# A change to a kernel

A Trainium2 kernel in raw Bass. Each change is traced through the code before it is run; then its result is given, and at the end why.

## The inputs

From the reference program:

~~~python
D_MODEL = 1024
BATCH = 1
SEQ = 256
DEPTH = 2
GRID_W = 64
CTX_LEN = 256
EPS = 1e-6
ROPE_BASE = 10000.0
ATTN_BLOCK = 128
A_HEADS = 4
A_DK = 128
A_DV = 128
A_WIDTH = A_HEADS * A_DK
HGRN_CHUNK = 16
B_HEADS = 4
B_HALF = 64
B_DV = 2 * B_HALF
B_WIDTH = B_HEADS * B_DV
EVEN_IN = 5 * A_WIDTH + 3 * B_WIDTH
C_HEADS = 16
C_KV_HEADS = 4
C_HEAD_DIM = 64
C_WINDOW = 128
ODD_IN = (C_HEADS + 2 * C_KV_HEADS) * C_HEAD_DIM
N_EXPERTS = 16
N_GROUPS = 4
EXPERTS_PER_GROUP = N_EXPERTS // N_GROUPS
TOP_K = 2
D_EXPERT = 1024
MOE_BLOCK = 128
N_EVEN = (DEPTH + 1) // 2
N_ODD = DEPTH // 2
F32 = jnp.float32
DEPTH_2 = 1
F_GROUP_W = 128
F_WIDTH = D_MODEL // 2
F_GROUPS = F_WIDTH // F_GROUP_W
D_INNER = (3 * D_MODEL) // 2
SSD_HEAD_DIM = 64
SSD_HEADS = D_INNER // SSD_HEAD_DIM
SSD_GROUPS = 4
D_STATE = 128
CONV_W = 3
CHUNK = 128
CONV_CH = D_INNER + 2 * SSD_GROUPS * D_STATE
N_BRANCH = 2
P_IN = F_WIDTH + D_INNER + CONV_CH + 2 * SSD_HEADS + N_BRANCH * D_MODEL
EC_FACTOR = 2
def setup_inputs(seed=0):
    out = dict(first_inputs(seed))
    for name, value in second_inputs(seed + 1).items():
        if name != "x":
            out[name + "_2"] = value
    return out
def setup_inputs(seed=0):
    import zlib
    import numpy as np
    out = dict(_drawn_inputs(seed))
    spreads = {}
    factors = {'hgrn_lb_logits': 3.872,
     'hgrn_onorm_g': 3.215,
     'swa_sink': 8.0,
     'norm_ffn_post_2': 4.029,
     'd_skip_2': 2.953}
    for name, (base, spread) in spreads.items():
        noise = np.random.default_rng([zlib.crc32(name.encode()), seed]).standard_normal(out[name].shape)
        drawn = base * np.exp(spread * noise) if base else spread * noise
        out[name] = __import__('jax').numpy.asarray(drawn.astype(out[name].dtype))
    for name, factor in factors.items():
        out[name] = (out[name] * factor).astype(out[name].dtype)
    return out
~~~

## The kernel

This version passes the check below. Parts that the changes do not touch are left out, as marked.

~~~python
import math
import numpy as np
import concourse.bass as bass
from concourse import mybir
P = 128
D = 1024
NS = 5
SLOT = 8 * 512
F32 = mybir.dt.float32
U32 = mybir.dt.uint32
I32 = mybir.dt.int32
F32R = mybir.dt.float32r
ALU = mybir.AluOpType
ACT = mybir.ActivationFunctionType
AX = mybir.AxisListType
# ... lines 16 to 18 left out
C_ID, C_LE, C_LT, C_GE, C_COS, C_SIN, C_ROT, C_NF, C_NB = 0, 128, 256, 384, 512, 768, 1024, 1152, 1280
# ... lines 20 to 76 left out
        self.sem, self.base, self.step = sem, base, step
# ... lines 78 to 82 left out
    def new(self, name, by, step=1):
        idle = self.idle.setdefault(by, [])
        if idle:
            sem, base = idle.pop(0)
        else:
            self.made += 1
            sem, base = self.nc.alloc_semaphore(f"{name}_{self.made}"), 0
        sig = Sig(sem, base, step)
        sig.by = by
        return sig
    def retire(self, total, *sigs):
        for s in sigs:
            self.idle[s.by].append((s.sem, s.base + s.step * total))
class Steps:
    def __init__(self, eng, sem):
        self.eng, self.sem, self.n = eng, sem, 0
    def add(self, ins):
        ins.then_inc(self.sem, 1)
        self.n += 1
    @property
    def now(self):
        return self.sem, self.n
    def settle(self, ins):
        self.add(ins)
        self.eng.wait_ge(self.sem, self.n)
# ... lines 108 to 110 left out
        self.slot, self.use, self.prev, self.order, self.count = [], [], [], [], {"pe": 0, "dve": 0}
    def add(self, key, src, by, k=8, width=512):
        self.at[key] = len(self.rows)
        self.rows.append((src, by, k, width))
        self.order.append(self.count[by])
        self.count[by] += 1
# ... lines 117 to 135 left out
def program(nc, I, out):
    pe, dve, act, pool, sp = nc.tensor, nc.vector, nc.scalar, nc.gpsimd, nc.sync
    S = Signals(nc)
    vs = Steps(dve, nc.alloc_semaphore("vector_step"))
# ... lines 140 to 161 left out
    X = fixed("X", 4 * D).rearrange("p (c d) -> p c d", c=4)
    MOD = fixed("MOD", D, parts=12)
    KC = fixed("KC", C_KEEP + 3)[:, 0:C_KEEP]
# ... lines 165 to 174 left out
    ident = KC[:, C_ID:C_ID + P]
    PS = nc.alloc_psum_tensor("PS", [P, 4096], F32)[:, :]
    def bank(i, n=1):
        return PS[:, i * 512:(i + n) * 512]
    def room(name, words, at, dt=F32, parts=P):
        assert at + words <= ROOM, (name, at + words)
        return tile(name, words, A0 + at, dt, parts)
    def chunked(a, c):
        return a.rearrange("p (c n) -> p c n", c=c)
# ... lines 184 to 192 left out
    def mm(o, l, r, start, stop, **kw):
        return pe.matmul(o, l, r, start=start, stop=stop, **kw)
    W = Pieces()
# ... lines 196 to 268 left out
        s, (_, _, k, width) = W.slot[n], W.rows[n]
# ... lines 270 to 292 left out
    def sync_pieces(start, end):
        for n in range(start, end):
            src, by, k, width = W.rows[n]
# ... lines 296 to 300 left out
            dst, _ = piece(next_key[n])
            sp.dma_start(dst, src).then_inc(landed(n)[0], 16)
    next_key = {n: key for key, n in W.at.items()}
    class Cut:
# ... lines 305 to 322 left out
        def vector(self, i):
            if i >= self.n:
                return
            w, _ = self.weights(i)
# ... lines 327 to 361 left out
    def two(a):
        return a.rearrange("p (c t) -> p c t", c=2)
    def of_chunk(parts, c):
        return tuple((lambda k, a=a: a[:, k, c * P:(c + 1) * P]) for a in parts)
    def normed(chunks, shift, scale, H, HT, rs, squares, there=()):
        n = len(chunks)
        groups = [r for r in range(2) if any(c // 2 == r for c in chunks)]
        squared, rooted, odd = S.new("squared", "act"), S.new("rooted", "act"), S.new("odd_turned", "act")
        meant, made, even = S.new("meant", "dve"), S.new("made", "dve"), S.new("even_turned", "dve")
        spread, turned = S.new("spread", "pe"), S.new("turned", "pe")
# ... lines 372 to 435 left out
    def small(n):
        small_top[0] += n
        return column(small_top[0] - n, n)
# ... lines 439 to 445 left out
    MODS = []
    for tag, half, bias, gains, dst, js in (
            ("ada0", 0, I["ada_b"][0], ((2, I["norm_mix_g"][0]), (8, I["norm_ffn_g"][0])), None, range(2)),
            ("ada0", 0, I["ada_b"][0], ((2, I["norm_mix_g"][0]), (8, I["norm_ffn_g"][0])), M0, range(2, 6)),
            ("ada1", 0, I["ada_b"][1], ((2, I["norm_mix_g"][1]), (8, I["norm_ffn_g"][1])), M1, range(6)),
            ("ada2", 1, I["b_mod_2"][0], ((2, I["norm_mix_pre_2"][0]), (4, I["norm_mix_post_2"][0]),
                                          (8, I["norm_ffn_pre_2"][0]), (10, I["norm_ffn_post_2"][0])), M2, range(6))):
# ... lines 453 to 465 left out
    def mod_gpsimd(u):
        _, _, bias, gains, _, _, h = MODS[u]
        _, GB, br = mod_tiles(u)
# ... lines 469 to 479 left out
    def mod_tensor(u):
        tag, half, _, _, _, js, h = MODS[u]
        sums, _, br = mod_tiles(u)
# ... lines 483 to 500 left out
    def mod_vector(u):
        tag, _, _, _, dst, js, h = MODS[u]
        sums, GB, _ = mod_tiles(u)
        for _ in js:
# ... lines 505 to 512 left out
    def mod_scalar(u):
        _, _, _, _, dst, js, h = MODS[u]
        _, GB, _ = mod_tiles(u)
        for _ in js:
# ... lines 517 to 521 left out
        for _ in g:
# ... lines 523 to 710 left out
    def level_tiles(d, c):
        _, _, ee, kk, qq, _, _, _ = hgrn_tiles[d]
# ... lines 713 to 737 left out
            ins.then_inc(R["summed"].sem, 1)
# ... lines 739 to 805 left out
    def hgrn_scalar(d):
# ... lines 807 to 809 left out
        for step, c in enumerate(chunk_order(d)):
            es, _ = level_tiles(d, c)
# ... lines 812 to 824 left out
                    ins.then_inc(R["exped"].sem, 1)
# ... lines 826 to 838 left out
    def hgrn_tensor(d):
        kt_, cum, ee, kk, qq, A_, tA, Sf = hgrn_tiles[d]
        S_, R = h4(Sf), recur[d]
        for step, c in enumerate(chunk_order(d)):
            Qf = Q[:, c, :, :].rearrange("p h t -> p (h t)")
            _, ws = level_tiles(d, c)
# ... lines 845 to 861 left out
                    last.then_inc(R["scored"].sem, 1)
# ... lines 863 to 951 left out
    rope_t = room("rope", 256, 9216)
# ... lines 953 to 959 left out
    gate_used, lam_summed, raw = S.new("gate_used", "dve"), S.new("lambda_summed", "dve"), S.new("raw_taken", "dve")
    roped, rope_made = S.new("roped", "dve"), S.new("rope_made", "pe")
    cutB = Cut(in_units[1], 16, cut_bufs)
    NZ = XROWS // P
# ... lines 964 to 992 left out
    def project_b_vector():
        def rope(dst, i, b):
# ... lines 995 to 1037 left out
    def project_b_tensor():
        def rope(src, i, b):
# ... lines 1040 to 1068 left out
    YC = chunked(room("YC", 2048, 2048), 4)
    Pm = [[room("weights", 512, 12032 + 2048 * m + 512 * i) for i in range(4)] for m in range(2)]
    aT = [room("weights_T", 512, 16128 + 512 * i) for i in range(2)]
    small_top[0] = 392
    sts = [small(8) for _ in range(4)]
    ss = small(16)
    scored, maxed = S.new("scored", "pe"), S.new("maxed", "dve")
    exped, mixed = S.new("exped", "act"), S.new("mixed", "dve")
    turned, valued = S.new("turned", "pe"), S.new("valued", "pe")
    even_taken, odd_taken, y_taken = S.new("even_taken", "dve"), S.new("odd_taken", "act"), S.new("y_taken", "dve")
# ... lines 1079 to 1081 left out
    def staggered(n, *stages):
        for i in range(n + len(stages) - 1):
            for k, stage in enumerate(stages):
                if stage and 0 <= i - k < n:
                    stage(i - k)
    def diff_tensor():
        def scores(u):
            qi, h = divmod(u, 4)
            k0, nk = keys_of(qi)
            if u > 1:
                pe.wait_ge(*exped(u - 2))
            for m in range(2):
                pr = slice(64 * m, 64 * m + 64)
                mm(bank(2 * (u % 2) + m)[:, 0:nk], QA[pr, h, qi * P:(qi + 1) * P], KA[pr, h, k0:k0 + nk],
                   True, True).then_inc(scored.sem, 1)
        def turn(u):
# ... lines 1098 to 1100 left out
            if u > 1:
                pe.wait_ge(*(even_taken, odd_taken)[u % 2](u // 2 - 1))
            for j in range(nk // P):
                last = pe.transpose(b[:, j * P:(j + 1) * P], Pm[0][u % 4][:, j * P:(j + 1) * P], ident)
            last.then_inc(turned.sem, 1)
        def values(u):
            qi, h = divmod(u, 4)
            k0, nk = keys_of(qi)
            pe.wait_ge(*(even_taken, odd_taken)[u % 2](u // 2))
            if h == 0 and qi > 1:
                pe.wait_ge(*y_taken(qi - 2))
# ... lines 1112 to 1114 left out
            last.then_inc(valued.sem, 1)
        staggered(16, scores, None, None, turn, values)
    def diff_scalar():
        def exps(u):
            nk, st = keys_of(u // 4)[1], sts[u % 4]
            act.wait_ge(*maxed(u))
            for m in range(2):
                ins = act.activation(Pm[m][u % 4][:, 0:nk], bank(2 * (u % 2) + m)[:, 0:nk], ACT.Exp,
                                     bias=st[:, m:m + 1], scale=0.125, accum_out=st[:, 2 + m:3 + m])
            ins.then_inc(exped.sem, 1)
        def take(u):
            nk = keys_of(u // 4)[1]
            if u % 2:
                act.wait_ge(*turned(u))
                if u > 1:
                    act.wait_ge(*valued(u - 2))
                act.copy(aT[1][:, 0:nk], bank(5)[:, 0:nk]).then_inc(odd_taken.sem, 1)
# ... lines 1132 to 1134 left out
    def diff_vector():
        def maxima(u):
            nk, st = keys_of(u // 4)[1], sts[u % 4]
            if u > 3:
                dve.wait_ge(*turned(u - 4))
            for m in range(2):
                dve.wait_ge(*scored(2 * u + m))
                vs.add(dve.tensor_reduce(st[:, m:m + 1], bank(2 * (u % 2) + m)[:, 0:nk], AX.X, ALU.max))
            dve.wait_ge(*vs.now)
            dve.tensor_scalar(st[:, 0:2], st[:, 0:2], -0.125, None, ALU.mult).then_inc(maxed.sem, 1)
        def mix(u):
            nk, st = keys_of(u // 4)[1], sts[u % 4]
            a0, a1 = (Pm[m][u % 4][:, 0:nk] for m in range(2))
            dve.wait_ge(*exped(u))
# ... lines 1149 to 1152 left out
        def take(u):
            nk = keys_of(u // 4)[1]
            if u % 2 == 0:
                dve.wait_ge(*turned(u))
                if u > 1:
                    dve.wait_ge(*valued(u - 2))
                dve.tensor_copy(aT[0][:, 0:nk], bank(4)[:, 0:nk]).then_inc(even_taken.sem, 1)
        def keep(u):
            if u % 4 == 3:
                dve.wait_ge(*valued(u))
                dve.tensor_copy(YB[:, u // 4, :], bank(6 + u // 4 % 2)).then_inc(y_taken.sem, 1)
        dve.wait_ge(*sub_in(0))
        staggered(16, maxima, None, mix, take, keep)
        dve.wait_ge(*y_taken(3))
        for c in allc:
            vs.add(dve.tensor_tensor(Pm[0][c], YB[:, c, :], YB[:, c, :], ALU.mult))
        dve.wait_ge(*vs.now)
        for c in allc:
            vs.add(dve.tensor_reduce(ss[:, 4 * c:4 * c + 4], h4(Pm[0][c]), AX.X, ALU.add))
        dve.wait_ge(*vs.now)
# ... lines 1173 to 1196 left out
    added, gained = S.new("added", "dve"), S.new("gained", "dve")
    x_squared = S.new("x_squared", "act")
# ... lines 1199 to 1217 left out
    def wo_scalar():
        for t in range(8):
            c, j = t // 2, 4 * (t % 2)
            act.wait_ge(*y_turned(t))
            act.copy(YP_[0][:, j:j + 4, c * P:(c + 1) * P], chunked(bank(t), 4)).then_inc(y_high.sem, 1)
        for i in range(8):
            cutW.scalar(i)
        for c in allc:
            act.wait_ge(*gained(4 + c))
            if c:
                act.wait_ge(*x_squared(c - 1))
            act.activation(SQ, X[:, c, :], ACT.Square, accum_out=XS[:, c:c + 1]).then_inc(x_squared.sem, 1)
    def wo_vector():
# ... lines 1231 to 1241 left out
        for h in range(2):
# ... lines 1243 to 1247 left out
            for c in allc:
                k = 4 * h + c
                if k > 1:
                    dve.wait_ge(*gained(k - 2))
                dve.tensor_tensor(branch[c % 2], bank(k), gate_rows[c // 2][:, sl], ALU.mult).then_inc(added.sem, 1)
                dve.wait_ge(*added(k))
                dve.tensor_tensor(X[:, c, sl], X[:, c, sl], branch[c % 2], ALU.add).then_inc(gained.sem, 1)
# ... lines 1255 to 1264 left out
    def routed(layer, chunks, BL, zeroed, resume):
# ... lines 1266 to 1411 left out
        class Blocks:
# ... lines 1413 to 1442 left out
            def unit(self, i):
                m, j = divmod(i, 24)
                w, there, _ = self[m, "gud"[j // 8], j // 4 % 2]
# ... lines 1446 to 1456 left out
        def wide_turn_tensor(B, t, src):
# ... lines 1458 to 1461 left out
            last.then_inc(B.turned.sem, 1)
        def wide_turn_scalar(B, t, dst, j):
            act.wait_ge(*B.turned(t))
            act.copy(dst[0][:, j:j + 4, :], chunked(bank(6 + t % 2), 4)).then_inc(B.high.sem, 1)
# ... lines 1466 to 1516 left out
        def wide_out_scalar(B, m):
# ... lines 1518 to 1520 left out
            act.copy(yo[m % 2][:, 512:1024], bank(5)).then_inc(B.y[1].sem, 1)
# ... lines 1522 to 1616 left out
        def narrow_in_tensor(B, m):
# ... lines 1618 to 1620 left out
            for i in range(8):
                last = pe.transpose(bank(4)[:, i * 64:(i + 1) * 64], xe[m % 2][0:64, i * P:(i + 1) * P], ident[0:64, 0:64])
            last.then_inc(B.x_turned.sem, 1)
        def narrow_in_scalar(B, m):
            act.wait_ge(*B.x_turned(m))
            act.copy(xeT[m % 2], chunked(bank(4), 8)).then_inc(B.x_taken.sem, 1)
        def narrow_pair(B, m, mt, T, b):
            for part in range(2):
                w, there, _ = B[m, mt, part]
# ... lines 1630 to 1635 left out
        def narrow_tensor(B, m):
# ... lines 1637 to 1649 left out
            for j in range(4):
                last = pe.transpose(bank(5)[:, j * P:(j + 1) * P], hid[i][:, j * P:(j + 1) * P], ident)
# ... lines 1652 to 1681 left out
        def fetch(m):
            if m > 1:
                pool.wait_ge(*(B.turned(B.turn_of(m - 2, "x") + 1) if wide else B.x_turned(m - 2)))
# ... lines 1685 to 1721 left out
        def more_sync(m):
            expert = nc.sync.value_load(OE[0:1, m:m + 1], min_val=0, max_val=15)
            if m > 1:
                sp.wait_ge(*(B2.turned(B2.turn_of(m - 2, "x") + 1) if wide else B2.x_turned(m - 2)))
# ... lines 1726 to 1773 left out
        if wide:
            S.retire(64, B.turned, B.high, B.low)
# ... lines 1776 to 1778 left out
        R = [room("row", D, D * i) for i in range(2 * nch)]
        fg = room("final_g", D, 8192)
# ... lines 1781 to 1785 left out
        gained, x_squared = S.new("gained", "dve"), S.new("x_squared", "act")
        def combine_gpsimd():
# ... lines 1788 to 1794 left out
            if layer:
                pool.dma_start(fg, to_all(I["final_norm_g"], D)).then_inc(fg_in.sem, 16)
            pool.wait_ge(*gate_spread(len(groups) - 1))
            pool.dma_start(MOD, (M1, M2)[layer]).then_inc(mod_in2.sem, 16)
        def combine_tensor():
            for r in groups:
                for h in range(2):
                    last = mm(bank(2 * r + h), ident[0:12, 10 + r:11 + r].to_broadcast([12, P]),
                              MOD[:, h * 512:h * 512 + 512], True, True)
                last.then_inc(gate_spread.sem, 1)
        def combine_scalar():
            for i in range(nch):
                act.wait_ge(*row_in[i](1))
                act.mul(R[2 * i + 1], R[2 * i + 1], wk[1][:, i:i + 1]).then_inc(scaled.sem, 1)
            for i, c in enumerate(chunks):
                act.wait_ge(*gained(i))
                if i:
                    act.wait_ge(*x_squared(i - 1))
                act.activation(SQ, X[:, c, :], ACT.Square, accum_out=XS[:, c:c + 1]).then_inc(x_squared.sem, 1)
        def combine_vector():
            for i, c in enumerate(chunks):
# ... lines 1816 to 1820 left out
                dve.tensor_tensor(X[:, c, :], X[:, c, :], a, ALU.add).then_inc(gained.sem, 1)
# ... lines 1822 to 1824 left out
        combine_vector()
        sp.wait_ge(*row_in[0 if layer else nch - 1](1))
        sync_pieces(*resume)
        for eng in (pe, act, dve):
            meet(eng)
        S.retire(2, *row_in)
        S.retire(len(groups), gate_spread)
        S.retire(nch, scaled, gained, x_squared)
        return mod_in2(0), fg_in(0) if layer else None, fg
    mod_there, _, _ = routed(0, allc, P, xp_zero(2 * NZ - 17), (end0, end0 + 10))
    HT = chunked(room("HT", 8 * 512, 0), 8)
    H = chunked(room("H", 4 * D, 4096), 4)
# ... lines 1837 to 1851 stand in the diff
    norm1 = normed(allc, 0, 2, H, HT, XS, None, there=(mod_there,))
    def qkv_done(u):
        return consumed(W.at["qkv", u // 4 if u < 8 else 2]) if u in (3, 7, 15) else projected(u - (u > 3) - (u > 7))
    def qkv_dst(u):
        return QC[:, u, :] if u < 8 else KK[:, u - 8, :] if u < 12 else VC[:, u - 12, :]
    def qkv_gpsimd():
        after_meeting(pool, met[pe].n)
        pool.dma_start(swa, two(I["consts"][:, C_SWA:C_SWA + 1024])).then_inc(swa_in.sem, 16)
        pool.dma_start(sink, to_all(I["swa_sink"][0], 16)).then_inc(sink_in.sem, 16)
    def qkv_tensor():
        def rope(r):
            pe.wait_ge(*raw(r))
            if r > 3:
                pe.wait_ge(*roped(r - 4))
            mm(bank(4 + r % 4)[:, 0:256], KC[:, C_ROT:C_ROT + P], qkv_dst(r)[:, 0:256], True, True).then_inc(rope_made.sem, 1)
        for s in norm1.ready:
            pe.wait_ge(*s)
        for u in range(16):
# ... lines 1870 to 1872 left out
            if u > 3:
                pe.wait_ge(*raw(u - 4))
            b = bank(u % 4)
            for half in range(2 if 8 <= u < 12 else 1):
                for c in range(8):
                    if u < 8:
                        last = mm(b[:, 0:256], w[:, c, u % 4 * P:(u % 4 + 1) * P], HT[:, c, 0:256], c == 0, c == 7)
                    elif u < 12:
                        last = mm(b[64 * half:64 * half + 64, :], w[:, c, 64 * (u - 8):64 * (u - 7)], HT[:, c, :], c == 0, c == 7)
                    else:
                        last = mm(b[:, 0:256], HT[:, c, (u - 12) * P:(u - 11) * P], w[:, c, 256:512], c == 0, c == 7)
            last.then_inc(used.sem if u in (3, 7, 15) else projected.sem, 1)
            if 0 < u < 13:
                rope(u - 1)
# ... lines 1887 to 1893 stand in the diff
            dve.wait_ge(*rope_made(r))
            if r:
                dve.wait_ge(*roped(r - 1))
            vs.add(dve.tensor_tensor(rope_t, bank(4 + r % 4)[:, 0:256], KC[:, C_SIN:C_SIN + 256], ALU.mult))
            vs.settle(dve.tensor_tensor(a, a, KC[:, C_COS:C_COS + 256], ALU.mult))
            dve.tensor_tensor(a, a, rope_t, ALU.add).then_inc(roped.sem, 1)
    qkv_gpsimd()
    norm1.tensor()
    norm1.scalar()
    norm1.vector()
    qkv_tensor()
    qkv_scalar()
    qkv_vector()
    for eng in (pe, act, dve):
        meet(eng)
# ... lines 1909 to 2017 stand in the diff
            for c in xc:
                for k in range(8):
# ... lines 2020 to 2037 stand in the diff
        for h in range(2):
            sl = slice(h * 512, h * 512 + 512)
            for c in xc:
                k = 2 * h + c
                dve.wait_ge(*(consumed(W.at["owo", h]) if c else projected(h)))
                if k > 1:
                    dve.wait_ge(*gained(k - 2))
                dve.tensor_tensor(branch[c], bank(4 * (1 - h) + c), gate_row[:, sl], ALU.mult).then_inc(added.sem, 1)
                dve.wait_ge(*added(k))
                dve.tensor_tensor(X[:, c, sl], X[:, c, sl], branch[c], ALU.add).then_inc(gained.sem, 1)
    owo_tensor()
    owo_scalar()
# ... lines 2050 to 2057 stand in the diff
    def second_inputs_gpsimd():
        after_meeting(pool, met[pe].n)
        pool.dma_start(X[:, 2:4, :], I["ctx_2"][0].rearrange("(c p) d -> p c d", p=P)).then_inc(x2_in.sem, 16)
        pool.dma_start(cwr[0:60, :], I["conv_w_2"][0].rearrange("k (c p) -> (k c) p", p=P)).then_inc(cw_in.sem, 16)
        pool.dma_start(cwr[60:80, :], I["conv_b_2"][0].rearrange("(c p) -> c p", p=P)).then_inc(cw_in.sem, 16)
        pool.dma_start(dtb, to_all(I["dt_bias_2"][0].rearrange("a b -> (a b)"), 48)).then_inc(ssd_in.sem, 16)
        pool.dma_start(alog, to_all(I["a_log_2"][0].rearrange("a b -> (a b)"), 48)).then_inc(ssd_in.sem, 16)
        pool.dma_start(dsk, to_all(I["d_skip_2"][0], 24)).then_inc(ssd_in.sem, 16)
    def wide_ring_sync():
        for i in range(3):
            wide_slots[5 + i] = room("ring", SLOT, ROOM - (3 - i) * SLOT)
        after_meeting(sp, met[pe].n)
        sync_pieces(end0 + 2 * NS, end1)
# ... lines 2071 to 2075 left out
    def last_norm_vector():
        dve.tensor_scalar(XS[:, 0:2], XS[:, 0:2], 1.0 / D, EPS, ALU.mult, ALU.add).then_inc(last_scaled.sem, 1)
        dve.wait_ge(*last_rooted(0))
        vs.settle(dve.reciprocal(XS[:, 0:2], XS[:, 0:2]))
        dve.wait_ge(*fg_there)
        for c in xc:
            dve.scalar_tensor_tensor(out=X[:, c, :], in0=X[:, c, :], scalar=XS[:, c:c + 1], in1=fg,
# ... lines 2083 to 2090 left out
    H = chunked(room("H", 4 * D, 4096), 4)
# ... lines 2092 to 2099 left out
    rs2 = small(8)
    DT, U, DA, AC, NA, EA, WS, ET = (small(192) for _ in range(8))
# ... lines 2102 to 2110 left out
    even_taken, odd_taken = S.new("even_taken", "dve"), S.new("odd_taken", "act")
# ... lines 2112 to 2117 left out
    def conv_tensor():
# ... lines 2119 to 2128 left out
        def turn(ch):
            if ch < 16:
                pe.wait_ge(*conv_silu(ch))
                if ch > 1:
                    pe.wait_ge(*(even_taken, odd_taken)[ch % 2](ch // 2 - 1))
                for c in allc:
                    last = pe.transpose(bank(4 + ch % 2)[:, c * P:(c + 1) * P], conv_dst(ch)[:, c * P:(c + 1) * P], ident)
                last.then_inc(conv_turned.sem, 1)
        def sums(ch):
            if ch == 0:
                pe.wait_ge(*dt_made(0))
                for d in range(2):
                    tri = KC[:, (C_LE, C_GE)[d]:(C_LE, C_GE)[d] + P]
                    mm(v4(bank(6)[:, 0:192])[:, :, 24 * d:24 * d + 24], tri, v4(DA)[:, :, 24 * d:24 * d + 24], True, True)
                mm(bank(6)[:, 192:384], ones, DA, True, True).then_inc(sums_made.sem, 1)
# ... lines 2144 to 2146 left out
        pe.transpose(bank(6)[:, 0:80], cwr[0:80, :], ident[0:80, 0:80]).then_inc(cw_turned.sem, 1)
# ... lines 2148 to 2153 left out
        staggered(20, convolve, None, turn, sums)
    def conv_scalar():
        def scale(ch):
# ... lines 2157 to 2160 left out
            act.activation(cv[ch % 4][:, 0:T], bank(ch % 4)[:, 0:T], ACT.Identity, bias=cw[:, 60 + ch:61 + ch],
# ... lines 2162 to 2166 left out
        def take(ch):
            if ch < 16 and ch % 2:
                act.wait_ge(*conv_turned(ch))
                act.copy(turn_dst(ch), chunked(bank(5), 4)).then_inc(odd_taken.sem, 1)
        def sums(ch):
            if ch == 0:
                act.wait_ge(*sums_taken(0))
                act.activation(ET, bank(6)[:, 192:384], ACT.Exp)
                act.activation(WS, WS, ACT.Exp)
                act.activation(EA, AC, ACT.Exp).then_inc(sums_exped.sem, 1)
        act.wait_ge(*dt_negated(0))
        acts.settle(act.activation(U, U, ACT.Exp))
        act.activation(U, U, ACT.Ln, bias=1.0)
        act.activation(alog, alog, ACT.Exp).then_inc(dt_exped.sem, 1)
        act.wait_ge(*cw_taken(0))
        staggered(20, scale, silu, take, sums)
    def conv_vector():
        def mix(ch):
# ... lines 2185 to 2193 left out
            dve.wait_ge(*vs.now)
# ... lines 2195 to 2198 left out
        def take(ch):
            if ch < 16 and ch % 2 == 0:
                dve.wait_ge(*conv_turned(ch))
                dve.tensor_copy(turn_dst(ch), chunked(bank(4), 4)).then_inc(even_taken.sem, 1)
        def sums(ch):
            if ch == 0:
                dve.wait_ge(*sums_made(0))
                vs.settle(dve.tensor_copy(AC, bank(6)[:, 0:192]))
                dve.tensor_tensor(WS, bank(6)[:, 192:384], AC, ALU.subtract).then_inc(sums_taken.sem, 1)
                dve.wait_ge(*sums_exped(0))
                dve.tensor_tensor(WS, WS, DT, ALU.mult)
                vs.settle(dve.tensor_scalar(NA, AC, -1.0, None, ALU.mult))
# ... lines 2211 to 2214 left out
        vs.settle(dve.tensor_tensor(v4(DT), v4(bank(7)[:, 0:192]), dtb.unsqueeze(1).to_broadcast([P, 4, 48]), ALU.add))
# ... lines 2216 to 2221 left out
        dve.tensor_tensor(v4(DA), v4(DT), alog.unsqueeze(1).to_broadcast([P, 4, 48]), ALU.mult).then_inc(dt_made.sem, 1)
        staggered(20, mix, None, take, sums)
# ... lines 2224 to 2236 left out
    S.retire(8, even_taken, odd_taken)
    def heads(a):
        return a.rearrange("p (h d) -> p h d", d=64)
    def by_head(a, c, d, g):
        return a[:, c * 48 + d * 24 + 6 * g:c * 48 + d * 24 + 6 * g + 6].unsqueeze(2).to_broadcast([P, 6, 64])
# ... lines 2242 to 2259 left out
    def states_vector():
        n, made_by = 0, []
        for k, (way, d, c, first) in enumerate(STATES):
            b = bank(4 * (k % 2), 4)
            if way == "to":
                if n > 1:
                    dve.wait_ge(*op_made(made_by[n - 2]))
                dve.tensor_tensor(heads(XWs[n % 2]), heads(XH[:, c, :]),
                                  WS[:, c * 48 + d * 24:c * 48 + d * 24 + 24].unsqueeze(2).to_broadcast([P, 24, 64]),
# ... lines 2269 to 2280 left out
                if not first:
                    dve.wait_ge(*vs.now)
# ... lines 2283 to 2311 left out
    def within_tensor(c):
        def decays(u):
# ... lines 2314 to 2316 left out
            for hh in range(2):
                for d in range(2):
                    o = bank(v % 3)[:, (hh * 2 + d) * P:(hh * 2 + d + 1) * P]
                    col = c * 48 + d * 24 + 2 * u + hh
                    mm(o, DA[:, col:col + 1].to_broadcast([P, P]), KC[:, (C_LE, C_GE)[d]:(C_LE, C_GE)[d] + P], True, False)
                    last = mm(o, ident, KC[:, (C_NF, C_NB)[d]:(C_NF, C_NB)[d] + P], False, True)
# ... lines 2323 to 2338 left out
        staggered(12, decays, None, None, products)
    def within_scalar(c):
        for u in range(12):
# ... lines 2342 to 2345 left out
            for hh in range(2):
                for d in range(2):
                    col = c * 48 + d * 24 + 2 * u + hh
                    sl = slice((hh * 2 + d) * P, (hh * 2 + d + 1) * P)
                    ins = act.activation(decay[v % 3][:, sl], bank(v % 3)[:, sl], ACT.Exp, bias=NA[:, col:col + 1])
            ins.then_inc(decay_exped.sem, 1)
    def within_vector(c):
        def weigh(u):
# ... lines 2354 to 2361 left out
            dve.wait_ge(*vs.now)
# ... lines 2363 to 2367 left out
            dve.wait_ge(*vs.now)
            dve.tensor_tensor(two(ww), two(ww), CB[:, u // 3 * P:(u // 3 + 1) * P].unsqueeze(1).to_broadcast([P, 2, P]),
                              ALU.mult).then_inc(weighed.sem, 1)
        def add(u):
            g = u // 3
            if u % 3 == 2:
                y = Y2[:, c, g * 384:(g + 1) * 384]
                dve.wait_ge(*y_made(12 * c + u))
                dve.tensor_tensor(y, y, bank(4 + g % 2)[:, 0:384], ALU.add).then_inc(y_added.sem, 1)
# ... lines 2377 to 2382 left out
        vs.settle(dve.tensor_tensor(heads(xd), heads(XH[:, c, :]), dsk.unsqueeze(2).to_broadcast([P, 24, 64]), ALU.mult))
        vs.settle(dve.tensor_tensor(Y2[:, c, :], Y2[:, c, :], xd, ALU.add))
        staggered(12, weigh, None, add)
# ... lines 2386 to 2397 left out
    dft, bgt = room("dft", 1280, 17408), room("gate_bias", 2 * D, 18688, parts=1)
    small_top[0] = 0
    rs = small(8)
# ... lines 2401 to 2404 left out
    even_taken, odd_taken = S.new("even_taken", "dve"), S.new("odd_taken", "act")
# ... lines 2406 to 2411 left out
    def z_tensor():
# ... lines 2413 to 2419 left out
        for c in xc:
            pe.wait_ge(*y_normed(c))
            for j in range(3):
                t = 3 * c + j
                for i in range(4):
                    k = 4 * j + i
                    last = pe.transpose(bank(t)[:, i * P:(i + 1) * P], Y2[:, c, k * P:(k + 1) * P], ident)
# ... lines 2427 to 2430 left out
    def z_scalar():
# ... lines 2432 to 2437 left out
        for c in xc:
# ... lines 2439 to 2441 left out
            act.activation(junk, Y2[:, c, :], ACT.Square, accum_out=rs[:, c:c + 1]).then_inc(y_squared.sem, 1)
        act.wait_ge(*y_scaled(0))
        act.activation(rs[:, 0:2], rs[:, 0:2], ACT.Sqrt).then_inc(y_rooted.sem, 1)
        for t in (1, 3, 5):
            act.wait_ge(*y_turned(t))
            act.copy(y_turn_dst(t), chunked(bank(t), 4)).then_inc(odd_taken.sem, 1)
    def z_vector():
# ... lines 2449 to 2461 left out
        for t in (0, 2, 4):
            dve.wait_ge(*y_turned(t))
            dve.tensor_copy(y_turn_dst(t), chunked(bank(t), 4)).then_inc(even_taken.sem, 1)
# ... lines 2465 to 2480 left out
    even_taken, odd_taken = S.new("even_taken", "dve"), S.new("odd_taken", "act")
# ... lines 2482 to 2543 left out
    def branch_scalar():
        for k in range(1, 18, 2):
            act.wait_ge(*branch_made(k))
            act.copy(BRANCH_DST[k], branch_bank(k)[:, 0:branch_width(k)]).then_inc(odd_taken.sem, 1)
    def branch_vector():
        for k in range(0, 18, 2):
            dve.wait_ge(*branch_made(k))
            dve.tensor_copy(BRANCH_DST[k], branch_bank(k)[:, 0:branch_width(k)]).then_inc(even_taken.sem, 1)
# ... lines 2552 to 2564 left out
    even_taken, odd_taken = S.new("even_taken", "dve"), S.new("odd_taken", "act")
    y_squared, y_scaled, y_rooted = S.new("y_squared", "act"), S.new("y_scaled", "dve"), S.new("y_rooted", "act")
    gained, x_squared = S.new("gained", "dve"), S.new("x_squared", "act")
    def gate_tensor():
# ... lines 2569 to 2585 left out
        pe.wait_ge(*even_taken(1))
        pe.wait_ge(*odd_taken(1))
# ... lines 2588 to 2597 left out
    def gate_scalar():
# ... lines 2599 to 2604 left out
        for t in (1, 3):
            act.wait_ge(*m_turned(t))
            act.copy(MT[:, 4:8, t // 2 * P:(t // 2 + 1) * P], chunked(bank(t), 4)).then_inc(odd_taken.sem, 1)
        for h in range(2):
            act.wait_ge(*consumed(W.at["wout", h]))
            act.copy(SB[:, 1, h * 512:h * 512 + 512], bank(5 + 2 * h)).then_inc(odd_taken.sem, 1)
        for c in xc:
            act.wait_ge(*((even_taken, odd_taken)[c](3)))
            if c:
                act.wait_ge(*y_squared(0))
            act.activation(junk, SB[:, c, :], ACT.Square, accum_out=rs[:, c:c + 1]).then_inc(y_squared.sem, 1)
        act.wait_ge(*y_scaled(0))
        act.activation(rs[:, 0:2], rs[:, 0:2], ACT.Sqrt).then_inc(y_rooted.sem, 1)
        for c in xc:
            act.wait_ge(*gained(c))
            if c:
                act.wait_ge(*x_squared(0))
            act.activation(SQ, X[:, c, :], ACT.Square, accum_out=XS[:, c:c + 1]).then_inc(x_squared.sem, 1)
    def gate_vector():
# ... lines 2624 to 2635 left out
        for t in (0, 2):
            dve.wait_ge(*m_turned(t))
            dve.tensor_copy(MT[:, 0:4, t // 2 * P:(t // 2 + 1) * P], chunked(bank(t), 4)).then_inc(even_taken.sem, 1)
        for h in range(2):
            dve.wait_ge(*out_made(h))
            dve.tensor_copy(SB[:, 0, h * 512:h * 512 + 512], bank(4 + 2 * h)).then_inc(even_taken.sem, 1)
        dve.wait_ge(*y_squared(1))
        dve.tensor_scalar(rs[:, 0:2], rs[:, 0:2], 1.0 / D, EPS, ALU.mult, ALU.add).then_inc(y_scaled.sem, 1)
# ... lines 2644 to 2646 left out
        for c in xc:
            vs.settle(dve.scalar_tensor_tensor(out=SB[:, c, :], in0=SB[:, c, :], scalar=rs[:, c:c + 1], in1=bank(0, 2),
                                               op0=ALU.mult, op1=ALU.mult))
            dve.tensor_tensor(X[:, c, :], X[:, c, :], SB[:, c, :], ALU.add).then_inc(gained.sem, 1)
# ... lines 2651 to 2680 left out
    even_taken, odd_taken = S.new("even_taken", "dve"), S.new("odd_taken", "act")
# ... lines 2682 to 2690 left out
    def choice_tensor():
# ... lines 2692 to 2711 left out
        for c in xc:
            pe.wait_ge(*(even_taken, odd_taken)[c](0))
# ... lines 2714 to 2716 left out
    def choice_scalar():
        act.wait_ge(*shifted(0))
        act.activation(af, af, ACT.Exp).then_inc(af_exped.sem, 1)
        for k in (1, 3, 5, 7):
            act.wait_ge(*xe_made(k))
            act.copy(XE[:, k, :], bank(k)).then_inc(odd_taken.sem, 1)
        act.wait_ge(*sw_turned(1))
        act.copy(SWT[:, :, P:2 * P], chunked(bank(1), 4)).then_inc(odd_taken.sem, 1)
    def choice_vector():
# ... lines 2726 to 2728 left out
        dve.tensor_tensor(a3, a3, rm.unsqueeze(2).to_broadcast([P, 2, 16]), ALU.subtract).then_inc(shifted.sem, 1)
# ... lines 2730 to 2732 left out
        dve.tensor_tensor(a3, a3, rm.unsqueeze(2).to_broadcast([P, 2, 16]), ALU.mult).then_inc(af_made.sem, 1)
# ... lines 2734 to 2752 left out
        for k in (0, 2, 4, 6):
            dve.wait_ge(*xe_made(k))
            dve.tensor_copy(XE[:, k, :], bank(k)).then_inc(even_taken.sem, 1)
        dve.wait_ge(*sw_turned(0))
        dve.tensor_copy(SWT[:, :, 0:P], chunked(bank(0), 4)).then_inc(even_taken.sem, 1)
# ... lines 2758 to 2772 left out
    ye_taken, summed = S.new("ye_taken", "act"), S.new("tokens_summed", "pe")
    even_taken, odd_taken, gate_spread = S.new("even_taken", "dve"), S.new("odd_taken", "act"), S.new("gate_spread", "pe")
    f_squared, f_scaled, f_rooted = S.new("f_squared", "act"), S.new("f_scaled", "dve"), S.new("f_rooted", "act")
    finished, out_stored = S.new("finished", "dve"), S.new("out_stored", "act_q", 16)
    def experts_tensor():
# ... lines 2778 to 2813 left out
        last.then_inc(summed.sem, 1)
# ... lines 2815 to 2817 left out
    def experts_scalar():
        for g in range(4):
# ... lines 2820 to 2822 left out
            for h in range(2):
                act.wait_ge(*consumed(W.at[2, 4 * g + 3, "d", 1]))
                act.copy(YE[:, g, h * 512:h * 512 + 512], bank(4 + h)).then_inc(ye_taken.sem, 1)
        act.wait_ge(*summed(0))
        for c in xc:
            act.copy(F2[:, c, 512:1024], bank(2 + c)).then_inc(odd_taken.sem, 1)
# ... lines 2829 to 2885 left out
~~~

## The check

Each version is built for the chip and then run in the instruction-level simulator with its race detector on. The run must end, and the outputs must be finite and agree with the reference within bounds. A version can fail by a data race, a semaphore race, a deadlock, NaN or inf, wrong values, a read of memory that it has not written, or a refusal by the build. The simulator fills memory that was never written with NaN and refuses most reads of bytes that still belong to an earlier tile. The race detector takes semaphore waits and drains, with what follows from them, as order. Queue order serves between TensorE's matmuls and transposes, except in the row-tile case below; on another engine it does not order a compute instruction's write after an earlier compute instruction's read, whatever the distance. It also counts as data races, when nothing orders them, two engines on one PSUM bank and 32-partition quadrant, reads included; two matmuls from different row tiles of one tiling mode into one bank and quadrant; and two Pool instructions in which different Q7 cores both read or both write the same 16 partitions, the cores being counted from each operand's start partition. A wait on an engine's compute instruction covers its earlier compute instructions. Most reads of SBUF or PSUM bytes last written under another tensor's name are refused, padding included.

## Change 1, to the kernel above

~~~diff
--- before.py
+++ after.py
@@ -1837,15 +1837,15 @@
     QC = chunked(room("QC", 2048, 4096), 8)
     KK = chunked(room("KK", 2048, 6144), 4)
     VC = chunked(room("VC", 1024, 8192), 4)
-    YC = chunked(room("YC", 2 * D, 9216), 2)
+    YT1 = chunked(room("YT1", 8 * 256, 9216), 8)
     swa = two(room("window", 1024, 11264))
     Sx = [room("weights", 512, 12288 + 512 * i) for i in range(4)]
-    aT = [room("weights_T", 512, 14336 + 512 * i) for i in range(2)]
-    rope_t = room("rope", 256, 15360)
+    aT = [[room("weights_T", 512, 14336 + 2048 * i + 512 * j) for j in range(4)] for i in range(2)]
+    diag = [room("shares", P, 18432 + P * i) for i in range(4)]
+    rope_t = room("rope", 256, 18944)
     small_top[0] = 0
     sink = small(16)
     sts = [small(4) for _ in range(4)]
-    rr = [small(16) for _ in range(2)]
     swa_in, sink_in = S.new("window_in", "pool_q", 16), S.new("sink_in", "pool_q", 16)
     projected, rope_made = S.new("projected", "pe"), S.new("rope_made", "pe")
     raw, roped = S.new("raw", "act"), S.new("roped", "dve")
@@ -1887,7 +1887,10 @@
     def qkv_scalar():
         for u in range(16):
             act.wait_ge(*qkv_done(u))
-            act.copy(qkv_dst(u), bank(u % 4)[:, 0:512 if 8 <= u < 12 else 256]).then_inc(raw.sem, 1)
+            if u < 8:
+                act.mul(qkv_dst(u), bank(u % 4)[:, 0:256], 0.125).then_inc(raw.sem, 1)
+            else:
+                act.copy(qkv_dst(u), bank(u % 4)[:, 0:512 if u < 12 else 256]).then_inc(raw.sem, 1)
     def qkv_vector():
         for r in range(12):
             a = qkv_dst(r)[:, 0:256]
@@ -1909,109 +1912,111 @@
     S.retire(13, projected)
     S.retire(12, rope_made, roped)
     S.retire(16, raw)
-    scored, biased, exped = S.new("scored", "pe"), S.new("biased", "dve"), S.new("exped", "act")
-    turned, valued = S.new("turned", "pe"), S.new("valued", "pe")
-    even_taken, odd_taken, y_taken = S.new("even_taken", "dve"), S.new("odd_taken", "act"), S.new("y_taken", "dve")
+    scored, masked, biased, exped = (S.new(n, by) for n, by in (("scored", "pe"), ("masked", "dve"), ("biased", "dve"), ("exped", "act")))
+    summed, turned, valued = S.new("summed", "dve"), S.new("turned", "pe"), S.new("valued", "pe")
+    even_taken, odd_taken, y_taken = S.new("even_taken", "dve"), S.new("odd_taken", "act"), S.new("y_taken", "act")
+    def head_of(u):
+        return u // 16, u % 16, u // 4
+    def value_bank(g):
+        return bank(7)[:, 256 * (g % 2):256 * (g % 2) + 256]
     def window_tensor():
         def scores(u):
-            qi, h = divmod(u, 16)
+            qi, h, g = head_of(u)
             pr = slice(64 * (h % 2), 64 * (h % 2) + 64)
-            if u > 3:
-                pe.wait_ge(*biased(u - 4))
-            mm(bank(u % 4), QC[pr, h // 2, qi * P:(qi + 1) * P], KK[pr, h // 4, :], True, True).then_inc(scored.sem, 1)
+            if u > 2:
+                pe.wait_ge(*exped(u - 3))
+            mm(bank(u % 3), QC[pr, h // 2, qi * P:(qi + 1) * P], KK[pr, h // 4, :], True, True).then_inc(scored.sem, 1)
         def turn(u):
-            b = bank(4 + u % 2)
-            pe.wait_ge(*exped(u))
-            if u > 1:
-                pe.wait_ge(*(even_taken, odd_taken)[u % 2](u // 2 - 1))
+            qi, h, g = head_of(u)
+            pe.wait_ge(*summed(u))
             for j in range(4):
-                last = pe.transpose(b[:, j * P:(j + 1) * P], Sx[u % 4][:, j * P:(j + 1) * P], ident)
+                if g and h % 4 == 0:
+                    pe.wait_ge(*(even_taken, odd_taken)[j % 2](2 * g - 2 + j // 2))
+                last = mm(bank(3 + j)[:, h % 4 * P:(h % 4 + 1) * P], Sx[u % 4][:, j * P:(j + 1) * P], diag[u % 4], True, True)
             last.then_inc(turned.sem, 1)
         def values(u):
-            h = u % 16
-            o8 = h % 8 * 64
-            pe.wait_ge(*(even_taken, odd_taken)[u % 2](u // 2))
-            if h % 8 == 0 and u > 8:
-                pe.wait_ge(*y_taken(u // 8 - 2))
-            for j in range(4):
-                last = mm(bank(6 + u // 8 % 2)[:, o8:o8 + 64], aT[u % 2][:, j * P:(j + 1) * P],
-                          VC[:, j, 64 * (h // 4):64 * (h // 4) + 64], j == 0, j == 3)
-            last.then_inc(valued.sem, 1)
+            qi, h, g = head_of(u)
+            if h % 4 == 3:
+                if g > 1:
+                    pe.wait_ge(*y_taken(g - 2))
+                for j in range(4):
+                    pe.wait_ge(*(even_taken, odd_taken)[j % 2](2 * g + j // 2))
+                    for odd in range(2):
+                        last = mm(value_bank(g)[64 * odd:64 * odd + 64, :], VC[:, j, 64 * (h // 4):64 * (h // 4) + 64],
+                                  aT[g % 2][j].rearrange("p (a b q) -> p a b q", a=2, b=2)[:, :, odd, :], j == 0, j == 3)
+                last.then_inc(valued.sem, 1)
         staggered(32, scores, None, turn, values)
     def window_scalar():
         def exps(u):
-            s, st = Sx[u % 4], sts[u % 4]
+            qi, h, g = head_of(u)
+            st = sts[u % 4]
             act.wait_ge(*biased(u))
-            act.activation(s, s, ACT.Exp, bias=st[:, 0:1], accum_out=st[:, 1:2])
-            act.activation(st[:, 2:3], sink[:, u % 16:u % 16 + 1], ACT.Exp, bias=st[:, 0:1]).then_inc(exped.sem, 1)
+            if u > 3:
+                act.wait_ge(*turned(u - 4))
+            act.activation(Sx[u % 4], bank(u % 3), ACT.Exp, bias=st[:, 0:1], accum_out=st[:, 1:2])
+            act.activation(st[:, 2:3], sink[:, h:h + 1], ACT.Exp, bias=st[:, 0:1]).then_inc(exped.sem, 1)
         def take(u):
-            if u % 2:
+            qi, h, g = head_of(u)
+            if h % 4 == 3:
                 act.wait_ge(*turned(u))
-                if u > 1:
-                    act.wait_ge(*valued(u - 2))
-                act.copy(aT[1], bank(5)).then_inc(odd_taken.sem, 1)
-        staggered(32, exps, None, take)
+                if g > 1:
+                    act.wait_ge(*valued(g - 2))
+                for j in (1, 3):
+                    act.copy(aT[g % 2][j], bank(3 + j)).then_inc(odd_taken.sem, 1)
+        def keep(u):
+            qi, h, g = head_of(u)
+            if h % 4 == 3:
+                act.wait_ge(*valued(g))
+                act.copy(YT1[:, h // 2 - 1:h // 2 + 1, qi * P:(qi + 1) * P], two(value_bank(g))).then_inc(y_taken.sem, 1)
+        staggered(32, exps, None, take, None, keep)
     def window_vector():
         def biases(u):
-            qi, h = divmod(u, 16)
-            s, st = Sx[u % 4], sts[u % 4]
+            qi, h, g = head_of(u)
+            st = sts[u % 4]
             dve.wait_ge(*scored(u))
+            far = bank(u % 3)[:, (1 - qi) * P:(2 - qi) * P]
+            dve.tensor_tensor(far, far, swa[:, qi, (1 - qi) * P:(2 - qi) * P], ALU.add).then_inc(masked.sem, 1)
+            dve.wait_ge(*masked(u))
+            vs.settle(dve.tensor_reduce(st[:, 0:1], bank(u % 3), AX.X, ALU.max))
+            dve.tensor_scalar(st[:, 0:1], st[:, 0:1], sink[:, h:h + 1], -1.0, ALU.max, ALU.mult).then_inc(biased.sem, 1)
+        def sums(u):
+            st = sts[u % 4]
+            dve.wait_ge(*exped(u))
             if u > 3:
                 dve.wait_ge(*turned(u - 4))
-            vs.settle(dve.scalar_tensor_tensor(out=s, in0=bank(u % 4), scalar=0.125, in1=swa[:, qi, :], op0=ALU.mult, op1=ALU.add))
-            vs.settle(dve.tensor_reduce(st[:, 0:1], s, AX.X, ALU.max))
-            dve.tensor_scalar(st[:, 0:1], st[:, 0:1], sink[:, h:h + 1], -1.0, ALU.max, ALU.mult).then_inc(biased.sem, 1)
+            vs.settle(dve.tensor_tensor(st[:, 1:2], st[:, 1:2], st[:, 2:3], ALU.add))
+            vs.settle(dve.reciprocal(st[:, 1:2], st[:, 1:2]))
+            dve.tensor_scalar(diag[u % 4], ident, st[:, 1:2], None, ALU.mult).then_inc(summed.sem, 1)
         def take(u):
-            qi, h = divmod(u, 16)
-            st = sts[u % 4]
-            dve.wait_ge(*exped(u))
-            vs.settle(dve.tensor_tensor(st[:, 1:2], st[:, 1:2], st[:, 2:3], ALU.add))
-            vs.add(dve.reciprocal(rr[qi][:, h:h + 1], st[:, 1:2]))
-            if u % 2 == 0:
+            qi, h, g = head_of(u)
+            if h % 4 == 3:
                 dve.wait_ge(*turned(u))
-                if u > 1:
-                    dve.wait_ge(*valued(u - 2))
-                dve.tensor_copy(aT[0], bank(4)).then_inc(even_taken.sem, 1)
-        def keep(u):
-            qi, h = divmod(u, 16)
-            if h % 8 == 7:
-                dve.wait_ge(*valued(u))
-                dve.wait_ge(*vs.now)
-                dve.tensor_tensor(YC[:, qi, (h - 7) * 64:(h + 1) * 64].rearrange("p (h d) -> p h d", h=8),
-                                  bank(6 + u // 8 % 2).rearrange("p (h d) -> p h d", h=8),
-                                  rr[qi][:, h - 7:h + 1].unsqueeze(2).to_broadcast([P, 8, 64]), ALU.mult).then_inc(y_taken.sem, 1)
+                if g > 1:
+                    dve.wait_ge(*valued(g - 2))
+                for j in (0, 2):
+                    dve.tensor_copy(aT[g % 2][j], bank(3 + j)).then_inc(even_taken.sem, 1)
         dve.wait_ge(*swa_in(0))
         dve.wait_ge(*sink_in(0))
-        staggered(32, biases, None, take, keep)
+        staggered(32, biases, sums, take)
     window_tensor()
     window_scalar()
     window_vector()
     for eng in (pe, act, dve):
         meet(eng)
-    S.retire(32, scored, biased, exped, turned, valued)
+    S.retire(32, scored, masked, biased, exped, summed, turned)
     S.retire(16, even_taken, odd_taken)
-    S.retire(4, y_taken)
+    S.retire(8, valued, y_taken)
     S.retire(1, swa_in, sink_in)
     xc = (0, 1)
-    YT1 = chunked(room("YT1", 8 * 256, 0), 8)
     gate_row = room("gate_row", D, 4096)
     branch = [room("branch", 512, 5120 + 512 * i) for i in range(2)]
-    turned, even_taken, odd_taken = S.new("turned", "pe"), S.new("even_taken", "dve"), S.new("odd_taken", "act")
     gate_spread, gate_taken = S.new("gate_spread", "pe"), S.new("gate_taken", "dve")
     projected, added, gained = S.new("projected", "pe"), S.new("added", "dve"), S.new("gained", "dve")
     x_squared = S.new("x_squared", "act")
     def owo_tensor():
-        for t in range(4):
-            c, g = divmod(t, 2)
-            for i in range(4):
-                k = 4 * g + i
-                last = pe.transpose(bank(t)[:, i * P:(i + 1) * P], YC[:, c, k * P:(k + 1) * P], ident)
-            last.then_inc(turned.sem, 1)
         for h in range(2):
             last = mm(bank(6 + h), ident[0:12, 4:5].to_broadcast([12, P]), MOD[:, h * 512:h * 512 + 512], True, True)
         last.then_inc(gate_spread.sem, 1)
-        pe.wait_ge(*even_taken(1))
-        pe.wait_ge(*odd_taken(1))
         for h in range(2):
             w, n = piece(("owo", h))
             pe.wait_ge(*landed(n))
@@ -2020,18 +2025,12 @@
                     last = mm(bank(4 * (1 - h) + c), YT1[:, k, c * P:(c + 1) * P], w[:, k, :], k == 0, k == 7)
                 last.then_inc(used.sem if c else projected.sem, 1)
     def owo_scalar():
-        for t in (1, 3):
-            act.wait_ge(*turned(t))
-            act.copy(YT1[:, 4:8, t // 2 * P:(t // 2 + 1) * P], chunked(bank(t), 4)).then_inc(odd_taken.sem, 1)
         for c in xc:
             act.wait_ge(*gained(2 + c))
             if c:
                 act.wait_ge(*x_squared(c - 1))
             act.activation(SQ, X[:, c, :], ACT.Square, accum_out=XS[:, c:c + 1]).then_inc(x_squared.sem, 1)
     def owo_vector():
-        for t in (0, 2):
-            dve.wait_ge(*turned(t))
-            dve.tensor_copy(YT1[:, 0:4, t // 2 * P:(t // 2 + 1) * P], chunked(bank(t), 4)).then_inc(even_taken.sem, 1)
         dve.wait_ge(*gate_spread(0))
         dve.tensor_copy(gate_row, bank(6, 2)).then_inc(gate_taken.sem, 1)
         dve.wait_ge(*gate_taken(0))
@@ -2050,8 +2049,8 @@
     owo_vector()
     for eng in (pe, act, dve):
         meet(eng)
-    S.retire(4, turned, added, gained)
-    S.retire(2, even_taken, odd_taken, projected, x_squared)
+    S.retire(4, added, gained)
+    S.retire(2, projected, x_squared)
     S.retire(1, gate_spread, gate_taken)
     cw, cwr, dtb, alog, dsk = (column(a, n) for a, n in ((1976, 80), (2056, 128), (2184, 48), (2232, 48), (2280, 24)))
     x2_in, cw_in, ssd_in = S.new("x2_in", "pool_q", 16), S.new("conv_in", "pool_q", 16), S.new("ssd_in", "pool_q", 16)
~~~

### Trace

1. The diff in order, no judgement.
   - Tiles: `YC` becomes `YT1` (words 9216–11264). `aT` becomes 2×4 tiles (14336–18432). `diag` is four 128-word tiles (18432–18944). `rope_t` moves to 18944–19200. `rr` goes.
   - `qkv_scalar`: units 0–7 use `act.mul(..., 0.125)`.
   - Signals: adds `masked` and `summed` on dve; `y_taken` moves to act.
   - Window stage: scores use banks 0–2, transposes use banks 3–6, values use the two halves of bank 7.
   - Retire counts: 32, 16, 8, 1.
   - `owo`: the transposes of `YC`, their copies and their waits go; `YT1` at word 0 goes.

2. Space. The top is 19200 words. A later tile of this program, `room("gate_bias", 2 * D, 18688, parts=1)`, already needs 20736 under the same assertion. The new tiles are disjoint. Space closes.

3. Scaling. `act.mul(qkv_dst(u), bank(u % 4)[:, 0:256], 0.125)` scales Q before rope. Rope is linear, so the scores carry 0.125 as before. The mask is now added to `far = bank(u % 3)[:, (1 - qi) * P:(2 - qi) * P]` only. For qi=0 that is columns 128–255, for qi=1 columns 0–127. With a window of 128, the block's own 128 keys are in reach, and the remaining 256 columns lie outside the two roped key blocks. The mask's contents are left out, so this rests on the window constant. The add has one PSUM input and one SBUF input, and writes fp32 to PSUM, which is legal for VectorE.

4. Is a score bank overwritten early? `scores(u)` waits `exped(u - 3)`: u=3 reuses bank 0 after exped(0), and u=31 reuses bank 1 after exped(28). `exps(u)` is the last reader of `bank(u % 3)` and comes after `biased(u)`, so the vector reads are covered too. Units u and u-3 have opposite head parity, hence different row tiles on one bank, but the same wait separates them. Closed.

5. Is `st`, `Sx` or `diag` reused early? For u=4, `exps(4)` waits `turned(0)`. That follows `summed(0)`, the last read of `st[:, 1:2]`, and the matmul that reads `Sx[0]` and `diag[0]`. `sums(4)` also waits `turned(0)`. `biases(4)` writes `st[:, 0:1]`; the vector queue had already run `sums(0)`, which waits `exped(0)`, the last reader of that bias. Read-after-write pairs on dve go through `settle` or `masked`. Closed.

6. Transposes. `mm(bank(3 + j)[...], Sx, diag, True, True)` gives weights transposed and multiplied by the reciprocal. Every 128-column piece is a complete group, so clearing the bank's written bits loses no partial sum. For g=1, h%4=0, the waits are even_taken(0), odd_taken(0), even_taken(1), odd_taken(1) for j=0..3, matching two copies per engine per group. At g=7 the indices are 12 and 13. `aT[g % 2]` is rewritten after `valued(g - 2)`. Closed.

7. Value layout. Column (h%4)·128+q splits as (a b q), and `[:, :, odd, :]` picks heads 2a+odd, 256 columns. The output has 64 partitions at 64·odd. The moving view is [128,2,128] against a two-dimensional [64,256] output: the counts agree, and the printed lines show no builder rule on rank. For h=3 `keep` writes chunks 0–1 and for h=15 chunks 6–7, so `YT1` is fully written under its own name before `owo`. The two interleaved accumulation groups lie in different quadrants, which the Trainium skill's PSUM page states are independent.

8. Can the stages deadlock? At PE step 6 (g=0), `scores(6)` needs exped(3), `turn(4)` needs summed(4) and the takes of group 0, and then comes `values(3)`. Vector step 5 runs biases(5), sums(4), take(3), and PE step 5 has already run scores(5) and turn(3). Act step 7 runs `exps(7)`, whose `scores(7)` needs only exped(4), then `keep(3)`, which needs valued(0). At the tail, PE step 34 runs values(31) after the takes at step 33 on dve and act. No cycle.

9. Bank 7 holds both halves, so even and odd groups share one bank and all quadrants. `values` waits only `y_taken(g - 2)`, which guards its own half. Does anything order `keep` of group g-1, an ACT read of bank 7, before `values` of group g, a TensorE write there? The PSUM page says collisions go by bank and quadrant even at disjoint columns, and the check counts these.

10. First and middle trips. The first matmul of `values`, j=0, waits `even_taken(2 * g)` alone. For g=1 that is dve `take(7)` at vector step 9. Earlier in that step `sums(8)` waits `exped(8)`. On act, `exps(8)` stands at step 8, and `keep(3)`, the read of group 0, stands at step 7 before it. Thus even_taken(2) covers `keep(3)`. For g=4, `sums(20)` waits exped(20), after `keep(15)` at act step 19. The link is always `sums(4g+4)`.

11. Last trip, g=7, u=31. `sums(32)` does not exist. Vector step 32 runs `sums(31)`, which waits exped(31). Act step 31 issues `exps(31)`, then `keep(27)`, the read of group 6 in bank 7 columns 0–255. exped(31) therefore comes before that read and does not cover it. Vector step 33 runs `take(31)`, which waits turned(31) and valued(5), then raises even_taken(14).

12. Other paths to `values(31)`: y_taken(5) is `keep(23)` at act step 27; turn(31) waits summed(31), which reaches back only to exped(31); turn(28) waits odd_taken(12) and odd_taken(13), raised by `take(27)` at act step 29. None reaches `keep(27)`. odd_taken(14), from act step 33, does cover it, but is waited only at j=1, after both j=0 matmuls have been issued to bank 7 columns 256–511, partitions 0–127.

13. Retire totals match: 32 for the per-head signals, 16 for the takes, 8 for `valued` and `y_taken`. In `owo`, `YT1` was written by act before `meet`, and its matmuls use banks 0, 1, 4, 5 as before; the removed transposes leave no other consumer. Closed.

14. Forecast: layout, counts and progress hold. The fault met first is in the last group, where the ACT read of group 6 in bank 7 and the first TensorE writes of group 7 in the same bank and quadrants have no ordering path. In time the read probably ends earlier, but a detector that judges by waits should report a data race.

Verdict before the run: it fails with a data race (chance of passing: 14 in 100).

### Result

The version failed with a data race.

~~~text
PsumBankConflict: PSUM bank conflict (core 0): PE WRITE(PS) and the earlier Activation READ(PS) both use PSUM bank 7, partitions 0-31, and nothing orders them: the earlier instruction is Activation instruction #918 and engine PE is only synchronized with Activation instructions through #917.
Prior Instruction I-14534 : ACT TensorCopy wait:S[s_made_0_38]>=90 out=[dt.float32@YT1_107_13583_set+1152:[[2048, 128], [256, 2], [1, 128]]] in=[dt.float32@PS_set+3584:[[4096, 128], [1, 256]]]  update:S[grow_exp_1_53]++1
Current Instruction I-14360 :  PE Matmult wait:S[keyed_0_33]>=22 out=[dt.float32@PS_set+3840:[[4096, 64], [1, 256]]] in=[dt.float32@weights_T_117_13593_set:[[512, 128], [256, 2], [1, 128]], dt.float32@VC_106_13582_set+192:[[1024, 128], [1, 64]]] start_tensor_calc=True stop_tensor_calc=False tile_size=(128, 64) tile_position=(0, 0) 
~~~

## Trying a fix

Steps 11 and 12 found this. Activation #918 reads bank 7 from PS+3584 into YT1+1152, which is `keep(27)`, group 6. The PE write at PS+3840, with VC+192, is group 7's j=0 matmul. PE is ordered only through #917. `values` needs `y_taken(g - 1)`.

~~~diff
--- before.py
+++ after.py
@@ -1938,6 +1938,6 @@
             qi, h, g = head_of(u)
             if h % 4 == 3:
-                if g > 1:
-                    pe.wait_ge(*y_taken(g - 2))
+                if g:
+                    pe.wait_ge(*y_taken(g - 1))
                 for j in range(4):
                     pe.wait_ge(*(even_taken, odd_taken)[j % 2](2 * g + j // 2))
~~~

Every group now starts writing bank 7 only after the previous group's read has completed, and the older reads of its own half are covered too. No deadlock follows: `keep` of group g-1 stands at act step 4g+3 and needs `valued(g - 1)` from PE step 4g+2, while `values` of group g is at PE step 4g+6. Counts and space stay. What remains is the omitted mask contents, the numeric bounds and later left-out stages. Chance of passing: 88 in 100.

The patched version passed the check.

The run confirms that `y_taken(g - 1)` closes the race and that the remaining stages, bounds and left-out mask pass; the patched version was not run on a chip. It cures the fault with a real order and keeps the change whole. It adds an order only for the last group, between `keep(27)` and `values(31)`, since groups 1 to 6 already had that order.

## Why change 1 failed

The deciding rule is that two engines may not use one PSUM bank and quadrant without order, even at disjoint columns. It stands in the task's check and in the Trainium skill's PSUM page.

Before the change, values alternated between whole banks, `bank(6 + u // 8 % 2)`, so `y_taken(u // 8 - 2)` guarded everything that a new round touched.

On a chip the skill says such an overlap raises an error and spoils data. Whether it occurs is not run: a sum, a turn and a copy lie in between, so the read likely ends first.

The trace in hindsight. Steps 9 to 12 decided it, and their step counts hold when recounted.

Step 3 rested on the left-out mask, and step 14's "probably ends earlier" is a guess about timing. The result settles step 7's doubt about rank: the message prints the [256, 2], [1, 128] view as an issued matmul, so the build accepted it. The patched version keeps the mask, scaling and layout of steps 3 and 7, and it passed.

To carry over. When groups of matmuls write different columns of one PSUM bank and quadrant, check that each group's matmuls are ordered, by a wait or by what follows from one, against another engine's accesses to the other columns too. Trace the last group separately, because an order borrowed from a later unit's stage vanishes there.
